# Weight prefetch into extra buffers and a re-timed schedule for the units, merge, output projection, turns and queries of token blocks 1 to 3

A Trainium2 kernel in raw Bass, reviewed for correctness before it was run.

## The reference

~~~python
import math
import jax, jax.numpy as jnp
from jax import lax
import numpy as np
D_MODEL = 1024
BATCH = 1
SEQ = 512
DEPTH = 1
HG_HEADS = 8
HG_DK = 128
HG_DV = D_MODEL // HG_HEADS
HG_KW = HG_HEADS * HG_DK
HG_VW = HG_HEADS * HG_DV
CHUNK = 64
CV_WIDTH = D_MODEL
CV_GROUPS = 8
CONV_K = 3
PROJ_WIDTHS = (HG_KW, HG_KW, HG_VW, HG_VW, CV_WIDTH, CV_WIDTH, CV_WIDTH, D_MODEL, D_MODEL)
PROJ_W = sum(PROJ_WIDTHS)
SPLIT_IDX = tuple(int(v) for v in np.cumsum(PROJ_WIDTHS)[:-1])
N_KEYS = 128
N_EXPERTS = N_KEYS * N_KEYS
PK_HEADS = 8
PK_DKEY = 256
PK_HALF = PK_DKEY // 2
PK_TOPK = 16
PEER_BLOCK = 128
PLE_DIM = 256
LN_EPS = 1e-5
RMS_EPS = 1e-6
ALPHA = (2.0 * DEPTH) ** 0.25
BETA = (8.0 * DEPTH) ** -0.25
kernel_name = "hybrid_hgrn2_shortconv_peer_deepnorm"
def layer_norm(x, g, b):
    xf = x.astype(jnp.float32)
    mu = jnp.mean(xf, axis=-1, keepdims=True)
    xc = xf - mu
    var = jnp.mean(xc * xc, axis=-1, keepdims=True)
    return (xc * lax.rsqrt(var + LN_EPS) * g.astype(jnp.float32) + b.astype(jnp.float32)).astype(x.dtype)
def hgrn2_chunkwise(q, k, v, logf):
    bsz, seq = q.shape[0], q.shape[1]
    n = seq // CHUNK
    def to_chunks(t):
        return t.astype(jnp.float32).reshape(bsz, n, CHUNK, HG_HEADS, t.shape[-1]).transpose(0, 3, 1, 2, 4)
    q, k, v, logf = to_chunks(q), to_chunks(k), to_chunks(v), to_chunks(logf)
    bcum = jnp.cumsum(logf, axis=3)
    qe = q * jnp.exp(bcum)
    ke = k * jnp.exp(-bcum)
    causal = jnp.tril(jnp.ones((CHUNK, CHUNK), dtype=bool))
    a = jnp.einsum('bhnik,bhnjk->bhnij', qe, ke)
    a = jnp.where(causal, a, 0.0)
    o_intra = jnp.einsum('bhnij,bhnjv->bhniv', a, v)
    b_last = bcum[:, :, :, -1:, :]
    k_end = k * jnp.exp(b_last - bcum)
    ds = jnp.einsum('bhnck,bhncv->bhnkv', k_end, v)
    decay = jnp.exp(b_last[:, :, :, 0, :])
    def step(state, inp):
        d, dsn = inp
        return d[..., None] * state + dsn, state
    s0 = jnp.zeros((bsz, HG_HEADS, HG_DK, HG_DV), jnp.float32)
    _, s_prev = lax.scan(step, s0, (jnp.moveaxis(decay, 2, 0), jnp.moveaxis(ds, 2, 0)))
    s_prev = jnp.moveaxis(s_prev, 0, 2)
    o_inter = jnp.einsum('bhnck,bhnkv->bhncv', qe, s_prev)
    o = o_intra + o_inter
    return o.transpose(0, 2, 3, 1, 4).reshape(bsz, seq, HG_HEADS, HG_DV)
def causal_depthwise_conv3(u, w, b):
    seq = u.shape[1]
    up = jnp.pad(u, ((0, 0), (CONV_K - 1, 0), (0, 0)))
    y = b
    for j in range(CONV_K):
        y = y + up[:, j:j + seq, :] * w[j]
    return y
def token_mixer(x, w_in, lb, hg_norm_g, conv_w, conv_b, w_branch_a, w_branch_b, w_out):
    bsz, seq = x.shape[0], x.shape[1]
    z = x @ w_in
    q, fz, iv, og, cb, cc, ch, ga, gb = jnp.split(z, SPLIT_IDX, axis=-1)
    q = q.reshape(bsz, seq, HG_HEADS, HG_DK) * (HG_DK ** -0.5)
    fz = fz.reshape(bsz, seq, HG_HEADS, HG_DK).astype(jnp.float32)
    lbh = lb.reshape(HG_HEADS, HG_DK)
    f = lbh + (1.0 - lbh) * jax.nn.sigmoid(fz)
    logf = jnp.log(f)
    kin = (1.0 - lbh) * jax.nn.sigmoid(-fz)
    v = iv.reshape(bsz, seq, HG_HEADS, HG_DV)
    o = hgrn2_chunkwise(q, kin, v, logf)
    o = o * lax.rsqrt(jnp.mean(o * o, axis=-1, keepdims=True) + RMS_EPS)
    o = o * hg_norm_g.reshape(HG_HEADS, HG_DV).astype(jnp.float32)
    o = o.reshape(bsz, seq, HG_VW).astype(x.dtype) * jax.nn.silu(og)
    yc = cb * causal_depthwise_conv3(cc * ch, conv_w, conv_b)
    merged = jax.nn.sigmoid(ga) * (o @ w_branch_a) + jax.nn.sigmoid(gb) * (yc @ w_branch_b)
    return merged @ w_out
def peer(x, w_q, sub_keys, u, v):
    bsz, seq, d = x.shape
    xt = x.reshape((bsz * seq) // PEER_BLOCK, PEER_BLOCK, d)
    def block(xb):
        tb = xb.shape[0]
        qh = (xb @ w_q).reshape(tb, PK_HEADS, 2, PK_HALF)
        s = jnp.einsum('thpd,hpkd->thpk', qh, sub_keys).astype(jnp.float32)
        s1, i1 = lax.top_k(s[:, :, 0], PK_TOPK)
        s2, i2 = lax.top_k(s[:, :, 1], PK_TOPK)
        cand = (s1[..., :, None] + s2[..., None, :]).reshape(tb, PK_HEADS, PK_TOPK * PK_TOPK)
        cidx = (i1[..., :, None] * N_KEYS + i2[..., None, :]).reshape(tb, PK_HEADS, PK_TOPK * PK_TOPK)
        top, pos = lax.top_k(cand, PK_TOPK)
        eidx = jnp.take_along_axis(cidx, pos, axis=-1)
        g = jax.nn.softmax(top, axis=-1).astype(xb.dtype)
        ue = jnp.take(u, eidx, axis=0)
        h = jax.nn.gelu(jnp.einsum('thkd,td->thk', ue, xb), approximate=False)
        ve = jnp.take(v, eidx, axis=0)
        return jnp.einsum('thk,thkd->td', g * h, ve)
    out = lax.map(block, xt)
    return out.reshape(bsz, seq, d)
def setup_inputs(seed: int = 0) -> dict:
    key = jax.random.key(seed)
    ks = jax.random.split(key, 20)
    f32 = jnp.float32
    nrm = lambda k, shape, s: jax.random.normal(k, shape, f32) * s
    return {
        "x": nrm(ks[0], (BATCH, SEQ, D_MODEL), 1.0),
        "p": nrm(ks[1], (DEPTH, BATCH, SEQ, PLE_DIM), 1.0),
        "w_in": nrm(ks[2], (DEPTH, D_MODEL, PROJ_W), D_MODEL ** -0.5),
        "lb_param": nrm(ks[3], (DEPTH + 1, HG_KW), 0.5),
        "hg_norm_g": 1.0 + nrm(ks[4], (DEPTH, HG_VW), 0.02),
        "conv_w": nrm(ks[5], (DEPTH, CONV_K, CV_WIDTH), CONV_K ** -0.5),
        "conv_b": nrm(ks[6], (DEPTH, CV_WIDTH), 0.02),
        "w_branch_a": nrm(ks[7], (DEPTH, HG_VW, D_MODEL), BETA * HG_VW ** -0.5),
        "w_branch_b": nrm(ks[8], (DEPTH, CV_WIDTH, D_MODEL), BETA * CV_WIDTH ** -0.5),
        "w_out": nrm(ks[9], (DEPTH, D_MODEL, D_MODEL), BETA * D_MODEL ** -0.5),
        "ln1_g": 1.0 + nrm(ks[10], (DEPTH, D_MODEL), 0.02),
        "ln1_b": nrm(ks[11], (DEPTH, D_MODEL), 0.02),
        "pk_w_q": nrm(ks[12], (DEPTH, D_MODEL, PK_HEADS * PK_DKEY), D_MODEL ** -0.5),
        "pk_sub_keys": nrm(ks[13], (DEPTH, PK_HEADS, 2, N_KEYS, PK_HALF), PK_HALF ** -0.5),
        "pk_u": nrm(ks[14], (DEPTH, N_EXPERTS, D_MODEL), D_MODEL ** -0.5),
        "pk_v": nrm(ks[15], (DEPTH, N_EXPERTS, D_MODEL), BETA),
        "ln2_g": 1.0 + nrm(ks[16], (DEPTH, D_MODEL), 0.02),
        "ln2_b": nrm(ks[17], (DEPTH, D_MODEL), 0.02),
        "ple_w_gate": nrm(ks[18], (DEPTH, D_MODEL, D_MODEL), D_MODEL ** -0.5),
        "ple_w_proj": nrm(ks[19], (DEPTH, PLE_DIM, D_MODEL), PLE_DIM ** -0.5),
    }
def reference(x, p, w_in, lb_param, hg_norm_g, conv_w, conv_b, w_branch_a, w_branch_b, w_out,
              ln1_g, ln1_b, pk_w_q, pk_sub_keys, pk_u, pk_v, ln2_g, ln2_b, ple_w_gate, ple_w_proj):
    lb_all = jnp.cumsum(jax.nn.softmax(lb_param.astype(jnp.float32), axis=0), axis=0)
    for i in range(DEPTH):
        mix = token_mixer(x, w_in[i], lb_all[i], hg_norm_g[i], conv_w[i], conv_b[i],
                          w_branch_a[i], w_branch_b[i], w_out[i])
        x = layer_norm(ALPHA * x + mix, ln1_g[i], ln1_b[i])
        x = layer_norm(ALPHA * x + peer(x, pk_w_q[i], pk_sub_keys[i], pk_u[i], pk_v[i]), ln2_g[i], ln2_b[i])
        x = x + jax.nn.sigmoid(x @ ple_w_gate[i]) * (p[i] @ ple_w_proj[i])
    return x
_drawn_inputs = setup_inputs
def setup_inputs(seed=0):
    import zlib
    import numpy as np
    out = dict(_drawn_inputs(seed))
    spreads = {}
    factors = {'hg_norm_g': 5.348, 'conv_b': 4.018, 'ln2_g': 3.176, 'ln2_b': 3.194}
    for name, (base, spread) in spreads.items():
        noise = np.random.default_rng([zlib.crc32(name.encode()), seed]).standard_normal(out[name].shape)
        drawn = base * np.exp(spread * noise) if base else spread * noise
        out[name] = __import__('jax').numpy.asarray(drawn.astype(out[name].dtype))
    for name, factor in factors.items():
        out[name] = (out[name] * factor).astype(out[name].dtype)
    return out
~~~

## The kernel before

This version passed the check below.

Parts that the change does not touch are left out, as marked.

~~~python
from contextlib import ExitStack
import concourse.bass as bass
import numpy as np
from concourse import mybir
P = 128
F32 = mybir.dt.float32
F32R = mybir.dt.float32r
U32 = mybir.dt.uint32
ALU = mybir.AluOpType
ACT = mybir.ActivationFunctionType
AX_X = mybir.AxisListType.X
CW = 2 * P
def build(nc, x, x_t, p_t, w_a, w_in, vec_cols, w_branch_a, w_branch_b, w_out,
          ln1_g, ln1_b, pk_w_q, sub_keys_t, pk_uv, ln2_g, ln2_b, ple_w_gate, ple_w_proj, out):
    SEQ, D = x.shape[1], x.shape[2]
    TB = SEQ // P
    KT = D // P
    HEADS = 8
    CH = 64
    PKH = sub_keys_t.shape[1] // 2
    NK = sub_keys_t.shape[2]
    TOPK = 16
    ALPHA = 2.0 ** 0.25
    LN_EPS, RMS_EPS = 1e-5, 1e-6
    PLE = p_t.shape[2] * P
    UV, DR = 6, 4
    ITEMS = TB * PKH
    BLOCK_ROWS = TOPK * PKH
    ROWS = TOPK * ITEMS
    PIECES = [(0, 1), (1, TB)]
    xf = x.rearrange("a (b p) d -> p (a b) d", p=P)
    ctx = ExitStack()
    with ctx:
        K = 1024
# ... lines 35 to 50 left out
        ycT = place("ycT", [KT, SEQ], F32, o_mix + 16 * K)
        gaT = place("gaT", [KT, SEQ], F32, o_mix + 32 * K)
        gbT = place("gbT", [KT, SEQ], F32, o_mix + 48 * K)
        xTh = place("xTh", [KT, SEQ], F32R, o_xt)
        xTl = place("xTl", [KT, SEQ], F32R, o_xt + 16 * K)
        xT = place("xT", [KT, SEQ], F32, o_xt + 16 * K)
        raw = place("raw", [4, KT, CW], F32, o_raw)
        raw_w = place("raw_w", [2, KT, CW], F32, o_w)
        raw_y = place("raw_y", [2, KT, CW], F32, o_mix + 16 * K)
        raw_g = place("raw_g", [4, KT, CW], F32, o_mix + 32 * K)
        Z_SLOT = (6, 0, 2)
        def slot(i):
            if i < 4:
                return raw[:, i]
            if i < 6:
                return raw_w[:, i - 4]
            return raw_y[:, i - 6] if i < 8 else raw_g[:, i - 8]
        raw_a = place("raw_a", [4, 2, KT, P], F32, o_raw)
        w_hi = place("w_hi", [2, KT, P], F32R, o_w)
        w_lo = place("w_lo", [2, KT, P], F32R, o_w + 8 * K)
        def scratch(name, shape, offset, dt=F32):
            return place(name, shape, dt, offset)
        e_pos = scratch("e_pos", [2, SEQ], o_mix + 32 * K)
        qe = scratch("qe", [2, SEQ], o_mix + 36 * K)
        ke = scratch("ke", [2, SEQ], o_mix + 40 * K)
        og_silu = scratch("og_silu", [2, SEQ], o_mix + 48 * K)
        vT_sb = scratch("vT_sb", [SEQ], o_mix + 52 * K)
        v_tok = scratch("v_tok", [TB, P], o_mix + 54 * K)
        k_tok = scratch("k_tok", [TB - 1, P], o_mix + 56 * K)
# ... lines 80 to 97 left out
        HW = 4 * P
# ... lines 99 to 104 left out
        ZQ = 4
# ... lines 106 to 119 left out
        NV = 2 * HEADS + HEADS + 3 * KT + KT + 2 * KT + 2 * KT
# ... lines 121 to 173 left out
        eps_ln = small("eps_ln", [2])
        psum = ctx.enter_context(nc.psum_tensor("psum", [P, 8, 512], F32))
        B = [psum[:, i, :] for i in range(8)]
        x_cur = psum[:, 2:4, :].rearrange("p a d -> p (a d)")
        def sem(name):
            return ctx.enter_context(nc.semaphore(name))
        x_in = [sem(f"x_in{b}") for b in range(TB)]
        zh_done, zl_done, zk_done = sem("zh_done"), sem("zl_done"), sem("zk_done")
        xT_in = sem("xT_in")
        yc0_step, yc0_done, mix_step = sem("yc0_step"), sem("yc0_done"), sem("mix_step")
        vecs_in = sem("vecs_in")
        first_in = [sem(f"first_in{j}") for j in range(4)]
        raw_in = [sem(f"raw_in{i}") for i in range(12)]
        consts = sem("consts")
        lb_step = sem("lb_step")
        X_PARTS = [(0, 1), (1, 2), (2, 4), (4, 6), (6, 8)]
        xt_in = [sem(f"xt_in{i}") for i in range(len(X_PARTS))]
        xh_done, xl_done = sem("xh_done"), sem("xl_done")
        hi_done, lo_done, unit_done = sem("hi_done"), sem("lo_done"), sem("unit_done")
        f_sig, lnf_done, cum_done = sem("f_sig"), sem("lnf_done"), sem("cum_done")
        mid_done, dif_done = sem("mid_done"), sem("dif_done")
        ep_done, en_done, em_done = sem("ep_done"), sem("en_done"), sem("em_done")
        qe_done, ke_done = sem("qe_done"), sem("ke_done")
        vT_done, sgo_done, ogs_done = sem("vT_done"), sem("sgo_done"), sem("ogs_done")
        ych_done, ycl_done, mixh_done = sem("ych_done"), sem("ycl_done"), sem("mixh_done")
# ... lines 199 to 227 left out
        c_mm, c_out = sem("c_mm"), sem("c_out")
        wh_done, wl_done, x2l_done = sem("wh_done"), sem("wl_done"), sem("x2l_done")
        shift_step, half_done, g_sum = sem("shift_step"), sem("half_done"), sem("g_sum")
        g_mm, g_sig, p_mm, fin_step, x3_done = sem("g_mm"), sem("g_sig"), sem("p_mm"), sem("fin_step"), sem("x3_done")
        block = ctx.enter_context(nc.Block())
        TK, TK_DIFF = 22, 17
        TK0_DIFF = 21
        STEPS = 15
        def search_rows(i):
            if i == 1:
                return [k // 3 for k in range(STEPS)]
            if i == PKH:
                return [SCORE_ROW[0] + 2 + k // 2 for k in range(STEPS)]
            return [TOPK * (i - 2) + TOPK // 2 + k for k in range(STEPS)]
        UNITS = [(sect, 2 * cp + i) for cp in range(KT // 2) for sect in (6, 5, 4) for i in range(2)]
        UNITS += [(sect, 2 * cp + i) for sect in (7, 8) for cp in range(KT // 2) for i in range(2)]
        UNIT_MM = KT
        QUERY0_ROW = {4: 0, 5: 4, 6: 14, 7: 24}
        X_UNIT = 12
        EARLY = 2
        UNIT_ROW = [[-1] * UNIT_MM] * EARLY
        UNIT_ROW += [[(UNIT_MM * n + i) * 58 // (UNIT_MM * (len(UNITS) - EARLY)) for i in range(UNIT_MM)]
                     for n in range(len(UNITS) - EARLY)]
        UNIT_ROW[EARLY] = [-1] + UNIT_ROW[EARLY][1:]
        UNIT_END = [rows[-1] for rows in UNIT_ROW]
        MERGE_ROW = [58 + n * 23 // 128 for n in range(16 * KT)]
        OUT_ROW = [83 + n * 11 // 96 for n in range(4 * (TB - 1) * KT)]
        NORM_ROW = [None] + [OUT_ROW[-1] + 1 + 2 * b for b in range(1, TB)]
        TURN_ROW = [None] + [NORM_ROW[b] + 3 for b in range(1, TB)]
        Q0 = TURN_ROW[-1] + 2
        QUERY_ROW = [[Q0 + (n * 5 // 16 if h == 0 else 6 + n * 6 // 16 if h == 1 else 17 + 14 * (h - 2) + n * 9 // 16)
                      for n in range(2 * KT)] for h in range(PKH)]
        SCORE_ROW = [QUERY_ROW[h][-1] + 2 for h in range(PKH)]
        SEARCH = [(i, search_rows(i)) for i in range(1, ITEMS)]
        def shared(r):
            b, k = divmod(r, BLOCK_ROWS)
            if b == 0:
                if r <= OUT_ROW[-1] + 3:
                    return True
                return r % 3 == 1 and 106 <= r <= 120
            if b == 1:
                return k % 2 == 0 if 4 <= k <= 30 else 30 < k <= 104 and k % 3 == 1
            return k % 4 == 0 and 4 <= k <= 30
        SHARED = [r for r in range(ROWS) if shared(r)]
        SHARED_LAG = 1
        JOBS_FIRST = OUT_ROW[-1]
        ACC_ROW = [BLOCK_ROWS * b + t for b, t in enumerate((BLOCK_ROWS - 2, 118, 44, 44))]
        def shared_to(b):
            return len([q for q in SHARED if q < BLOCK_ROWS * (b + 1)])
        def v_count(r):
            return min(r + 1, ROWS - 1) - len([q for q in SHARED if q <= r])
        def v_reader(r):
            if r in SHARED:
                return acc_step, SHARED.index(r) + 1
            return v_used, v_count(r)
        MERGE_UV, QUERY_UV = 6, (7, 8)
        MERGE_R, QUERY_R = BLOCK_ROWS - 2 - 5 * (UV + 1), QUERY_ROW[-1][-1] + 11
        def uv_slots():
            last = {i: i - UV for i in range(UV)}
            slots = []
            for r in range(ROWS):
                if r == MERGE_R:
                    last[MERGE_UV] = r - ROWS
                if r == BLOCK_ROWS:
                    del last[MERGE_UV]
                if r == QUERY_R:
                    for n, i in enumerate(QUERY_UV):
                        last[i] = n - ROWS
                s = min(last, key=last.get)
# ... lines 297 to 299 left out
        UV_SLOT = uv_slots()
# ... lines 301 to 306 left out
        FIN_TURN = 5
        FIN_GATE = [8 + n for n in range(2 * KT)]
        FIN_P = [FIN_GATE[-1] + 2 + n for n in range(4)]
        P_BANK = (6, 4)
        LAST_PARTS = [(0, 512), (512, 768), (768, 1024)]
        LAST_BANK = (2, 3, 0)
        C_ROW = [2 * BLOCK_ROWS + 46 + 2 * n for n in range(4 * KT)]
        X1_ROW = BLOCK_ROWS * (TB - 1) + 36
        HI_ROW = [ROWS - 18 + n for n in range(KT)]
        GAIN, BIAS = 3 * HEADS + 4 * KT, 3 * HEADS + 5 * KT
        GAIN1, BIAS1 = 3 * HEADS + 6 * KT, 3 * HEADS + 7 * KT
        CONSTS = 12
        STATES = 2 * TB - 3
# ... lines 320 to 328 left out
        Q, FZ, IV, OG, CB, CC, CHH, GA, GB = range(9)
        A_UNITS = 4 * HEADS
        def unit_a(h, j):
            return 4 * h + j
        Z_PARTS = [(CHH, 0), (CC, 0), (CB, 0), (CHH, 1), (CC, 1), (CB, 1), (GA, 0), (GA, 1), (GB, 0), (GB, 1)]
        Z_BANK = [0, 1, 2, 0, 1, 2, 0, 1, 2, 0]
        LOADS = [(("a", hp, j), j) for hp in range(HEADS // 2) for j in range(4)]
        LOADS += [(("z", m, i), Z_SLOT[m % 3] + i) for m in range(len(Z_PARTS)) for i in range(2)]
        LOADS += [(("branch0", n, i), (0, 2, 8, 10)[n] + i) for n in range(4) for i in range(2)]
        LOADS += [(("out0", 0, i), 4 + i) for i in range(2)]
        LOADS += [(("unit", n), n) for n in range(2)]
        LOADS += [(("out0", 1, i), 2 + i) for i in range(2)]
        LOADS += [(("query", 0, h), (4, 5, 2)[h % 3]) for h in range(PKH)]
        LOADS += [(("unit", n), n - 2 if n < 4 else (n - 2) % 3) for n in range(2, len(UNITS) // 2)]
        LOADS += [(("merge", m), m % 3) for m in range(8)]
        LOADS += [(("out", c), (c + 2) % 3) for c in range(4)]
        LOADS += [(("query", 1, h), h % 2) for h in range(PKH)]
        SLOT = dict(LOADS)
        def loaded(*name):
            names = [n for n, slot in LOADS if slot == SLOT[name]]
            return raw_in[SLOT[name]], 16 * (names.index(name) + 1)
        def blocks(pc):
            return range(*PIECES[pc])
        USES, BANK = [], []
        def use(bk, *name):
            USES.append(name)
            BANK.append(bk)
        for m in range(len(Z_PARTS)):
            if m == 5:
                use(3, "ut", 0)
# ... lines 359 to 372 left out
        UNIT_BANK = (0, 1, 4, 5)
        use(UNIT_BANK[0], "unit", 0)
        for kh in range(2):
            use(2 + kh, "turn", 0, 0, kh)
        for h in range(4):
            if h == 1:
                use(UNIT_BANK[1], "unit", 1)
            for i in range(4):
                use(2 + i % 2 if h == 0 and i >= 2 else 6 + i % 2, "query", 0, h, i)
        for r in range(UNIT_END[-1] + 1):
            for h in range(4, PKH):
                for i in range(4):
                    if r == QUERY0_ROW[h] + 2 * (i // 2):
                        use(6 + i % 2, "query", 0, h, i)
            for n in range(len(UNITS)):
                if r == UNIT_END[n]:
                    use(UNIT_BANK[n % 4], "unit", n)
        rest = [("merge", 1, c, i) for c in range(4) for i in range(4)]
        rest += [("out", 1, c, b) for c in range(4) for b in blocks(1)]
        rest += [("turn", 1, b, kh) for b in blocks(1) for kh in range(2)]
        for n, name in enumerate(rest):
            use(4 + (n + 2) % 4, *name)
        for h in range(PKH):
            for i in range(4):
                use(4 + i % 2, "query", 1, h, i)
        USE = {name: n for n, name in enumerate(USES)}
        def by_vector_engine(u):
            if u[0] == "z":
                return Z_PARTS[u[1]][0] == CC
            if u[0] == "unit":
                return UNITS[u[1]][0] in (CC, CB)
            if u[0] == "query":
                return u[1:3] == (0, 0) and u[3] >= 2
            return u[0] in ("ut", "cbt", "branch0", "mixt", "out0", "merge", "out")
        def bank(r):
            return BANK[r]
        def t_reader(r):
            vector = by_vector_engine(USES[r])
            n = len([u for u in USES[:r + 1] if by_vector_engine(u) == vector])
            return (t_dve if vector else t_act), n
        ZT = len(Z_PARTS)
        TILES = [("z", m) for m in range(ZT)] + [("branch0", 2), ("branch0", 3), ("out0", 0), ("out0", 1)]
# ... lines 415 to 424 left out
        def last_in(bk):
            return max(r for r in range(len(USES)) if bank(r) == bk)
        def chunk_end(m):
            if m < 8:
                return USE["merge", 1, m // 2, 2 * (m % 2) + 1] + 1
            return USE["out", 1, m - 8, TB - 1] + 1
        @block.sync
        def _(sp):
            def load(j, hp):
                src = w_a[j, bass.ds(hp, 1)].rearrange("a p h k n -> p (a h) k n")
                sp.dma_start(raw_a[:, j], src).then_inc(raw_in[j], 16)
            sp.dma_start(raw_a[:, 0, 0], w_a[0, 0, :, 0]).then_inc(first_in[0], 16)
            for i in range(2, len(X_PARTS)):
# ... lines 438 to 442 left out
            for j in range(4):
                sp.dma_start(raw_a[:, j, 1], w_a[j, 0, :, 1]).then_inc(raw_in[j], 16)
            sp.dma_start(x0_sb[:], xf[:, 0, :]).then_inc(x_in[0], 16)
            with sp.Fori(1, HEADS // 2) as hp:
# ... lines 447 to 449 left out
            def fetch(src, *name):
                sp.dma_start(slot(SLOT[name]), src).then_inc(raw_in[SLOT[name]], 16)
            for m, (sect, q) in enumerate(Z_PARTS):
                for i in range(2):
# ... lines 454 to 467 left out
            for n in range(2):
                fetch_pair(w_branch_b[2 * n:2 * n + 2], "branch0", 2 + n)
            sp.wait_ge(t_done, USE["z", len(Z_PARTS) - 1] + 1)
            fetch_pair(w_out[0:2], "out0", 0)
            sp.dma_start(xT[:, :, P:], x_t[:, :, P:]).then_inc(xT_in, 16)
            def unit_fetch(n):
                sect, c = UNITS[2 * n]
                fetch(w_in[sect - CB, c // 2], "unit", n)
            sp.wait_ge(t_done, USE["branch0", 0] + 1)
            unit_fetch(0)
            unit_fetch(1)
            sp.wait_ge(t_done, USE["branch0", 1] + 1)
            fetch_pair(w_out[2:4], "out0", 1)
            sp.wait_ge(zl_done, ZQ * (ZT + 2))
            for i, g in enumerate((ln1_g, ln1_b)):
                sp.dma_start(ln1[i], g[0].partition_broadcast(P).rearrange("p (k t) -> p k t", t=P)).then_inc(ln1_in, 16)
            sp.wait_ge(zl_done, ZQ * (ZT + 3))
            fetch(pk_w_q[0], "query", 0, 0)
            fetch(pk_w_q[1], "query", 0, 1)
            sp.wait_ge(zl_done, ZQ * (ZT + 4))
            sp.dma_start(keysT[:], sub_keys_t).then_inc(keys_in, 16)
            fetch(pk_w_q[2], "query", 0, 2)
            sp.wait_ge(t_done, USE["unit", 1] + 1)
            unit_fetch(2)
            for h in (3, 4, 5):
                sp.wait_ge(t_done, USE["query", 0, h - 3, 1] + 1)
                fetch(pk_w_q[h], "query", 0, h)
            sp.wait_ge(t_done, USE["unit", 3] + 1)
            unit_fetch(3)
            for h in (6, 7):
                sp.wait_ge(t_done, USE["query", 0, h - 3, 1] + 1)
                fetch(pk_w_q[h], "query", 0, h)
            def first_parts(n):
                if n < TB:
                    sp.dma_start(x_of(n), xf[:, n, :]).then_inc(x_in[n], 16)
                else:
                    sp.dma_start(ln2_gain[:], ln2_g[0].partition_broadcast(P)).then_inc(ln2_in, 16)
            for n in range(4, len(UNITS) // 2):
                if n == 4:
                    sp.wait_ge(t_done, USE["query", 0, 5, 1] + 1)
                elif n < 7:
                    sp.wait_ge(t_done, USE["unit", 2 * (n - 3) + 1] + 1)
                else:
                    sp.wait_ge(t_done, USE["unit", 2 * (n - 3) + 1] + 1)
                unit_fetch(n)
                if n == X_UNIT:
                    sp.wait_ge(t_done, USE["query", 0, PKH - 1, 1] + 1)
                if X_UNIT <= n < X_UNIT + TB:
                    first_parts(n - X_UNIT + 1)
            def tail_fetch(m, src, *name):
                if m < 3:
                    sp.wait_ge(t_done, USE["unit", len(UNITS) - 5 + 2 * m] + 1)
                else:
                    sp.wait_ge(t_done, chunk_end(m - 3))
                fetch(src, *name)
            for m in range(8):
                tail_fetch(m, (w_branch_a, w_branch_b)[m % 2][m // 2], "merge", m)
            for c in range(4):
                tail_fetch(8 + c, w_out[c], "out", c)
            def query_fetch(h):
                if h < 2:
                    sp.wait_ge(t_done, chunk_end(9 + h))
                else:
                    sp.wait_ge(t_done, USE["query", 1, h - 2, 1] + 1)
                fetch(pk_w_q[h], "query", 1, h)
            ov = out.rearrange("a (b p) d -> p (a b) d", p=P)
            def store(b):
                sp.wait_ge(x3_done, b + 1)
                sp.dma_start(ov[:, b, :], x2[:]).then_inc(stored, 16)
            def load_p(b):
                sp.dma_start(pT[:], p_t[b]).then_inc(p_in, 16)
            query_fetch(0)
            query_fetch(1)
            sp.wait_ge(t_done, chunk_end(11))
            sp.dma_start(w_ple[:], ple_w_proj).then_inc(ple_in, 16)
            sp.wait_ge(x1_done, TB)
            sp.dma_start(w_gate[:], ple_w_gate).then_inc(gate_in, 16)
            query_fetch(2)
            query_fetch(3)
            load_p(0)
            sp.wait_ge(acc_out, 2)
            sp.dma_start(ln2_bias[:], ln2_b[0].partition_broadcast(P)).then_inc(ln2_in, 16)
            query_fetch(4)
            query_fetch(5)
            query_fetch(6)
            store(0)
            load_p(1)
            query_fetch(7)
            store(1)
            load_p(2)
            store(2)
            load_p(3)
            for i, (d0, d1) in enumerate(LAST_PARTS):
                sp.wait_ge(x3_done, TB + i)
                sp.dma_start(ov[:, TB - 1, d0:d1], x2[:, d0:d1]).then_inc(stored, 16)
            sp.wait_ge(stored, 16 * (TB + len(LAST_PARTS) - 1))
        @block.gpsimd
        def _(pool):
# ... lines 566 to 581 left out
            for r in range(ROWS):
# ... lines 583 to 587 left out
                if r == MERGE_R:
                    pool.wait_ge(t_done, USE["merge", 1, 3, 3] + 1)
                elif r == QUERY_R:
                    pool.wait_ge(t_done, USE["query", 1, PKH - 1, 1] + 1)
                elif row_previous(r) is not None:
                    pool.wait_ge(*v_reader(row_previous(r)))
# ... lines 594 to 596 left out
        def _(act):
            def hi(n, s, kind_slot, half, loads):
                if isinstance(n, int) and n < 4:
                    act.wait_ge(first_in[kind_slot], 16)
                else:
                    act.wait_ge(raw_in[kind_slot], 16 * loads)
                if not (isinstance(n, int) and n < 2):
                    act.wait_ge(unit_done, n - 1)
# ... lines 605 to 715 left out
            L = HEADS // 2
# ... lines 717 to 801 left out
            def x_current(b):
# ... lines 803 to 806 left out
                else:
                    act.wait_ge(dot_done, BLOCK_ROWS * b)
                for i in range(2):
                    nc.scalar.activation(B[2 + i][:], x_of(b)[:, i * 512:(i + 1) * 512], ACT.Copy).then_inc(x1_cur, 1)
# ... lines 811 to 856 left out
            def c_copy(n):
                act.wait_ge(c_mm, n + 1)
                if n == 0:
                    act.wait_ge(t_done, USE["query", 1, PKH - 1, 1] + 1)
                i = n % 2
                nc.scalar.activation((gain_w, bias_w)[n // 2][:, i * 512:(i + 1) * 512], B[6 + i][:],
# ... lines 863 to 924 left out
        def _(dve):
            V = nc.vector
# ... lines 927 to 978 left out
            def states(g, s):
                dve.wait_ge(ds_done, g + 1)
                dve.wait_ge(em_done, g + 1)
                V.tensor_scalar(state[:, 0], B[6][:, 0:P], e_mid[:, s, 1:2], None, ALU.mult).then_inc(st_done, 1)
                for b in range(1, TB - 1):
                    dve.wait_ge(st_done, STATES * g + 2 * b - 1)
                    V.tensor_tensor(held[:], B[6][:, b * P:(b + 1) * P], state[:, b - 1], ALU.add).then_inc(st_done, 1)
                    dve.wait_ge(st_done, STATES * g + 2 * b)
                    V.tensor_scalar(state[:, b], held[:], e_mid[:, s, b + 1:b + 2], None, ALU.mult).then_inc(st_done, 1)
            def square_lo(g):
                dve.wait_ge(sqh_done, g + 1)
# ... lines 990 to 1039 left out
            def conv0(q):
                dve.wait_ge(zl_done, ZQ * len(Z_PARTS))
                r = USE["ut", q]
                dve.wait_ge(t_done, r + 1)
# ... lines 1044 to 1120 left out
            def conv_in(n):
# ... lines 1122 to 1124 left out
                dve.wait_ge(t_done, r + 1)
                dve.wait_ge(*t_reader(USE["unit", n - 2]))
                V.tensor_tensor(u[:, 2:], u[:, 2:], B[bank(r)][:, 0:SEQ - P], ALU.mult).then_inc(t_dve, 1)
                dve.wait_ge(*t_reader(r))
# ... lines 1129 to 1136 left out
            def conv_out(n):
# ... lines 1138 to 1141 left out
                V.tensor_tensor(ycT[:, c, P:], ycT[:, c, P:], B[bank(r)][:, 0:SEQ - P], ALU.mult).then_inc(t_dve, 1)
            def merge(pc, c, i):
                bs = blocks(pc)
                t = slice(bs[0] * P, (bs[-1] + 1) * P)
# ... lines 1146 to 1149 left out
                if i == 0 and c == 0:
                    dve.wait_ge(*t_reader(USE["unit", len(UNITS) - 1]))
                V.scalar_tensor_tensor(out=g, in0=g, scalar=1.0, in1=B[bank(r)][:, 0:n],
                                       op0=ALU.add, op1=ALU.mult).then_inc(t_dve, 1)
                if i >= 2:
                    k = 2 * c + i - 2
                    dve.wait_ge(*t_reader(r))
                    V.tensor_tensor(gaT[:, k, t], gaT[:, k, t], gbT[:, k, t], ALU.add).then_inc(merged, 1)
            def residual(pc, c, b):
                r = USE["out", pc, c, b]
                if c == 0:
# ... lines 1161 to 1163 left out
                V.scalar_tensor_tensor(out=xs, in0=xs, scalar=2.0 * ALPHA, in1=B[bank(r)][:, 0:CW],
                                       op0=ALU.mult, op1=ALU.add).then_inc(t_dve, 1)
            def norm_stats(src, step, ready=None):
                for i in range(2):
                    if ready:
# ... lines 1169 to 1204 left out
            def gained0():
                dve.wait_ge(ln1_in, 32)
                dve.wait_ge(t_done, USE["turn", 0, 0, 1] + 1)
                V.tensor_tensor(tiled(x0_sb[:]), tiled(x0_sb[:]), ln1[0], ALU.mult).then_inc(ln_step, 1)
                dve.wait_ge(ln_step, 3)
# ... lines 1210 to 1213 left out
            LOWEST = float(np.finfo(np.float32).min)
# ... lines 1215 to 1219 left out
            def search(i, k):
# ... lines 1221 to 1224 left out
                if k == 0:
                    dve.wait_ge(*t_reader(USE["query", min(i // PKH, 1), i % PKH, 3]))
                    for a in range(2):
                        V.max(best[:, a, 0:8], sc[:, a]).then_inc(tk, 1)
# ... lines 1229 to 1258 left out
                if k == 9:
                    dve.wait_ge(tk, base + 15)
                    V.max_index(pos[:, 8:16], top[:, 8:16], cand).then_inc(tk, 1)
                    V.tensor_scalar(top_e[:], top[:], top[:, 0:1], None, ALU.subtract).then_inc(tk, 1)
                if k == 10:
                    dve.wait_ge(tk, base + 16)
                    V.tensor_scalar(pos_hi, pos[:], 4, None, ALU.logical_shift_right).then_inc(tk, 1)
                    V.tensor_scalar(pos_lo, pos[:], TOPK - 1, None, ALU.bitwise_and).then_inc(tk, 1)
                if k == 11:
                    dve.wait_ge(tk, base + 19)
# ... lines 1269 to 1277 left out
                if k == 13:
# ... lines 1279 to 1281 left out
                    if i >= 2:
                        dve.wait_ge(coef_done, TOPK * (i - 1))
                    V.tensor_scalar(weight[:, s], top_e[:], e_rec[:, 0:1], None, ALU.mult).then_inc(weight_done, 1)
                if k == 14:
                    dve.wait_ge(tk, base + 22)
                    V.scalar_tensor_tensor(out=idx[:, s], in0=sel[:, 0], scalar=float(NK), in1=sel[:, 1],
                                           op0=ALU.mult, op1=ALU.add).then_inc(idx_done, 1)
            def search_first():
# ... lines 1290 to 1308 left out
                dve.wait_ge(tk0, 7)
                V.tensor_scalar(pos2[:, 0, 0:half], pos[:, 0:half], 3, None, ALU.logical_shift_right).then_inc(tk0, 1)
                V.tensor_scalar(pos2[:, 1, 0:half], pos[:, 0:half], half - 1, None, ALU.bitwise_and).then_inc(tk0, 1)
                def chosen(ks, n, step):
                    h4 = hot[:, 0:2 * half * n].rearrange("p (s k j) -> p s k j", s=2, k=half)
# ... lines 1314 to 1340 left out
                dve.wait_ge(tk0, 20)
                V.tensor_scalar(top_e[:], top[:], top[:, 0:1], None, ALU.subtract).then_inc(tk0, 1)
                V.max_index(pos[:, 8:16], top[:, 8:16], cand).then_inc(tk0, 1)
                dve.wait_ge(tk0, 22)
                V.tensor_scalar(pos2[:, 0, half:], pos[:, half:], 4, None, ALU.logical_shift_right).then_inc(tk0, 1)
                V.tensor_scalar(pos2[:, 1, half:], pos[:, half:], TOPK - 1, None, ALU.bitwise_and).then_inc(tk0, 1)
                chosen(slice(half, TOPK), TOPK, 24)
                dve.wait_ge(exp_done, 1)
                V.reciprocal(e_rec[:], e_sum[:]).then_inc(rec_done, 1)
                dve.wait_ge(rec_done, 1)
                V.tensor_scalar(weight[:, 0], top_e[:], e_rec[:, 0:1], None, ALU.mult).then_inc(weight_done, 1)
            def dot(r):
                if r % BLOCK_ROWS == 0:
                    dve.wait_ge(x1_cur, 2 * (r // BLOCK_ROWS) + 2)
                dve.wait_ge(*row_loaded(r))
                u = row_uv(r)[:, 0:D]
                V.tensor_tensor_reduce(u, u, x_cur[:], 1.0, 0.0, ALU.mult, ALU.add,
                                       dots[:, r % 32:r % 32 + 1]).then_inc(dot_done, 1)
            def sum_v(r):
# ... lines 1360 to 1364 left out
                if r == BLOCK_ROWS * (r // BLOCK_ROWS) or SHARED[n - 1] // BLOCK_ROWS < r // BLOCK_ROWS:
                    V.tensor_scalar(acc, v, c, None, ALU.mult).then_inc(acc_step, 1)
                else:
                    V.scalar_tensor_tensor(out=acc, in0=v, scalar=c, in1=acc, op0=ALU.mult, op1=ALU.add).then_inc(acc_step, 1)
            def fin_sum(b):
                if b > 0:
                    dve.wait_ge(stored, 16 * b)
                for i in range(2):
# ... lines 1373 to 1375 left out
                    else:
                        dve.wait_ge(v_used, v_count(BLOCK_ROWS * (b + 1) - 1))
                    V.scalar_tensor_tensor(out=x2[:, d], in0=x_of(b)[:, d], scalar=ALPHA, in1=B[i][:],
                                           op0=ALU.mult, op1=ALU.add).then_inc(acc_out, 1)
# ... lines 1380 to 1414 left out
            def last_norm():
# ... lines 1416 to 1425 left out
                dve.wait_ge(c_out, 4)
                V.tensor_scalar(bias_w[:], bias_w[:], rstd[:, 0:1], None, ALU.mult).then_inc(shift_step, 1)
                dve.wait_ge(shift_step, 1)
                V.scalar_tensor_tensor(out=gain_w[:], in0=gain_w[:], scalar=mean_var[:, 0:1], in1=bias_w[:],
                                       op0=ALU.mult, op1=ALU.subtract).then_inc(shift_step, 1)
                V.reciprocal(rstd[:, 1:2], rstd[:, 0:1]).then_inc(x2_rec, 1)
                dve.wait_ge(x2_rec, n + 1)
                V.tensor_scalar(half_rstd[:], rstd[:, 1:2], 0.5, None, ALU.mult).then_inc(half_done, 1)
            def last_shift(i):
                d0, d1 = LAST_PARTS[i]
# ... lines 1436 to 1468 left out
            def tail_row(r):
                for n, (sect, c) in enumerate(UNITS):
                    if sect == CC:
                        for j in (1, 0):
                            if r == UNIT_END[n] + 4 - j:
                                conv_tap(n, j)
                    if sect == CC and r == UNIT_END[n] + 2:
                        conv_in(n)
                    if sect == CB and r == UNIT_END[n] + 2:
                        conv_out(n)
                for n in range(16):
                    if r == MERGE_ROW[KT * n + KT - 1] + 3:
                        merge(1, n // 4, n % 4)
                for n in range(4 * (TB - 1)):
                    if r == OUT_ROW[KT * n + KT - 1] + 3:
                        residual(1, n // (TB - 1), 1 + n % (TB - 1))
                for b in range(1, TB):
                    if r == NORM_ROW[b]:
                        norm1_stats(b)
                    if r == NORM_ROW[b] + 1:
                        norm1_scale(b)
                    if r == NORM_ROW[b] + 2:
                        norm1_shift(b)
            for q in range(2):
                yc_low(q)
            zl(40)
            zl(41)
            mix0(0)
# ... lines 1497 to 1555 left out
        def _(pe):
            T = nc.tensor
# ... lines 1558 to 1560 left out
            def first_unit(bk):
# ... lines 1562 to 1571 left out
                last.then_inc(unit_done, 1)
            def unit(n, s, bk):
                pe.wait_ge(lo_done, n + 1)
                for k in range(KT):
# ... lines 1576 to 1580 left out
                last.then_inc(unit_done, 1)
            def turn(g, s):
                pe.wait_ge(vT_done, g + 1)
                if not (isinstance(g, int) and g < 1):
# ... lines 1585 to 1652 left out
            AFTER_HEADS = [(f_sig, 2 * HEADS), (qe_done, HEADS), (vT_done, HEADS), (ogs_done, HEADS),
# ... lines 1654 to 1713 left out
            def unit_mm(n, k):
                r = USE["unit", n]
                if k == 0:
                    if n == 0:
                        pe.wait_ge(xT_in, 16)
                    pe.wait_ge(*loaded("unit", n // 2))
                    t_free(r)
                half = n % 2
                last = T.matmul(B[bank(r)][:, 0:SEQ - P], slot(SLOT["unit", n // 2])[:, k, half * P:half * P + P],
                                xT[:, k, P:], start=(k == 0), stop=(k == KT - 1), skip_group_check=True)
                if k == KT - 1:
                    last.then_inc(t_done, 1)
            def merge(pc, c, i, ks=range(KT)):
                bs = blocks(pc)
                t = slice(bs[0] * P, (bs[-1] + 1) * P)
# ... lines 1729 to 1732 left out
                for k in ks:
                    if k == 0:
                        pe.wait_ge(*loaded("merge", 2 * c + ab))
                        if c == 0 and i == 2:
                            pe.wait_ge(*t_reader(USE["unit", UNITS.index((CB, KT - 1))]))
                        t_free(r)
                    last = T.matmul(B[bank(r)][:, 0:n], w[:, k, half * P:half * P + P],
                                    (oT, ycT)[ab][:, k, t], start=(k == 0), stop=(k == KT - 1), skip_group_check=True)
                    if k == KT - 1:
                        last.then_inc(t_done, 1)
            def out_chunk(pc, c, b, ks=range(KT)):
                w = slot(SLOT["out", c])
                r = USE["out", pc, c, b]
# ... lines 1746 to 1766 left out
            def query(pc, h, a, ks=range(KT)):
# ... lines 1768 to 1773 left out
                for k in ks:
                    if k == 0:
                        pe.wait_ge(*loaded("query", pc, h))
                        if h == 0 and pc > 0:
                            pe.wait_ge(*t_reader(USE["turn", pc, bs[-1], 1]))
                        t_free(r)
                    if (pc, h, a) == (0, 0, 0):
                        pe.wait_ge(*(t_reader(USE["turn", 0, 0, k // 4]) if k % 4 == 3 else (x1T_step, k - k // 4 + 1)))
                    last = T.matmul(B[bank(r)][:, 0:n], w[:, k, a * P:a * P + P], turned[:, k, :],
                                    start=(k == 0), stop=(k == KT - 1), skip_group_check=True)
# ... lines 1784 to 1797 left out
            FIRST = [min(r for r in range(BLOCK_ROWS * b, BLOCK_ROWS * (b + 1)) if r not in SHARED) for b in range(TB)]
# ... lines 1799 to 1873 left out
            def tail_row(r):
                for h in range(4, PKH):
                    if r == QUERY0_ROW[h]:
                        query(0, h, 0)
                        query(0, h, 1)
                    if r == QUERY0_ROW[h] + 2:
                        score(0, h)
                for n in range(len(UNITS)):
                    for i in range(UNIT_MM):
                        if r == UNIT_ROW[n][i]:
                            unit_mm(n, i)
                for n, t in enumerate(MERGE_ROW):
                    if r == t:
                        merge(1, n // (4 * KT), n // KT % 4, [n % KT])
                for n, t in enumerate(OUT_ROW):
                    if r == t:
                        m = n // KT
                        out_chunk(1, m // (TB - 1), 1 + m % (TB - 1), [n % KT])
                for b in range(1, TB):
                    if r == TURN_ROW[b]:
                        turn_x(1, b)
                for h in range(PKH):
                    for n, t in enumerate(QUERY_ROW[h]):
                        if r == t:
                            query(1, h, n // KT, [n % KT])
                    if r == SCORE_ROW[h]:
                        score(1, h)
            z_tile(0)
            turn(HEADS - 1, 1)
            z_tile(1)
            intra(HEADS - 1)
# ... lines 1905 to 1985 left out
def kernel(**inputs):
# ... lines 1987 to 2017 left out
    for name, a in laid.items():
        a = _np.ascontiguousarray(a)
        arrays[f"in_{name}"] = a
        args.append(nc.dram_tensor(f"in_{name}", a.shape, _mybir.dt.from_np(a.dtype), kind="ExternalInput").ap())
    out = nc.dram_tensor("out_x", inputs["x"].shape, F32, kind="ExternalOutput").ap()
# ... lines 2023 to 2026 left out
~~~

## The change

The change fetches projection weights further ahead. It borrows idle parts of `scores`, `gaT` and `gbT` as raw slots 12 to 14 and uses a four-slot ring for the later units, the merge and the output projection. The output projection now runs block by block instead of weight chunk by weight chunk, so the normalisation and turn of an early block can overlap the projection of later blocks. Unit, merge, query and search rows, the shared v rows and the extra gather slot move to fit.

~~~diff
--- before.py
+++ after.py
@@ -63,8 +63,10 @@
             if i < 4:
                 return raw[:, i]
             if i < 6:
                 return raw_w[:, i - 4]
+            if i >= 12:
+                return (scores[:, 0, :, 2 * P:], gaT[:, :, P:P + CW], gbT[:, :, P:P + CW])[i - 12]
             return raw_y[:, i - 6] if i < 8 else raw_g[:, i - 8]
         raw_a = place("raw_a", [4, 2, KT, P], F32, o_raw)
         w_hi = place("w_hi", [2, KT, P], F32R, o_w)
         w_lo = place("w_lo", [2, KT, P], F32R, o_w + 8 * K)
@@ -182,9 +184,9 @@
         xT_in = sem("xT_in")
         yc0_step, yc0_done, mix_step = sem("yc0_step"), sem("yc0_done"), sem("mix_step")
         vecs_in = sem("vecs_in")
         first_in = [sem(f"first_in{j}") for j in range(4)]
-        raw_in = [sem(f"raw_in{i}") for i in range(12)]
+        raw_in = [sem(f"raw_in{i}") for i in range(15)]
         consts = sem("consts")
         lb_step = sem("lb_step")
         X_PARTS = [(0, 1), (1, 2), (2, 4), (4, 6), (6, 8)]
         xt_in = [sem(f"xt_in{i}") for i in range(len(X_PARTS))]
@@ -236,36 +238,40 @@
         def search_rows(i):
             if i == 1:
                 return [k // 3 for k in range(STEPS)]
             if i == PKH:
-                return [SCORE_ROW[0] + 2 + k // 2 for k in range(STEPS)]
+                return [SCORE_ROW[0] + 2 + k // 3 for k in range(STEPS)]
+            if i in (PKH + 1, PKH + 2):
+                return [SCORE_ROW[i - PKH] + 2 + k * 4 // 5 for k in range(STEPS)]
             return [TOPK * (i - 2) + TOPK // 2 + k for k in range(STEPS)]
+        MERGE0 = 63
         UNITS = [(sect, 2 * cp + i) for cp in range(KT // 2) for sect in (6, 5, 4) for i in range(2)]
         UNITS += [(sect, 2 * cp + i) for sect in (7, 8) for cp in range(KT // 2) for i in range(2)]
         UNIT_MM = KT
         QUERY0_ROW = {4: 0, 5: 4, 6: 14, 7: 24}
         X_UNIT = 12
         EARLY = 2
         UNIT_ROW = [[-1] * UNIT_MM] * EARLY
-        UNIT_ROW += [[(UNIT_MM * n + i) * 58 // (UNIT_MM * (len(UNITS) - EARLY)) for i in range(UNIT_MM)]
+        UNIT_ROW += [[(UNIT_MM * n + i) * MERGE0 // (UNIT_MM * (len(UNITS) - EARLY)) for i in range(UNIT_MM)]
                      for n in range(len(UNITS) - EARLY)]
         UNIT_ROW[EARLY] = [-1] + UNIT_ROW[EARLY][1:]
         UNIT_END = [rows[-1] for rows in UNIT_ROW]
-        MERGE_ROW = [58 + n * 23 // 128 for n in range(16 * KT)]
-        OUT_ROW = [83 + n * 11 // 96 for n in range(4 * (TB - 1) * KT)]
-        NORM_ROW = [None] + [OUT_ROW[-1] + 1 + 2 * b for b in range(1, TB)]
+        MERGE_ROW = [MERGE0 + n * 24 // 128 for n in range(16 * KT)]
+        OUTS = [(c, b) for b in range(1, TB) for c in range(4)]
+        OUT_ROW = [MERGE_ROW[-1] + 2 + n // KT for n in range(len(OUTS) * KT)]
+        NORM_ROW = [None] + [OUT_ROW[4 * KT * b - 1] + 4 for b in range(1, TB)]
         TURN_ROW = [None] + [NORM_ROW[b] + 3 for b in range(1, TB)]
         Q0 = TURN_ROW[-1] + 2
-        QUERY_ROW = [[Q0 + (n * 5 // 16 if h == 0 else 6 + n * 6 // 16 if h == 1 else 17 + 14 * (h - 2) + n * 9 // 16)
-                      for n in range(2 * KT)] for h in range(PKH)]
+        QUERY_ROW = [[Q0 + (n * 5 // 16 if h == 0 else 6 + n * 6 // 16 if h == 1 else 17 + n * 9 // 16)
+                      if h < 3 else 123 + 14 * (h - 2) + n * 9 // 16 for n in range(2 * KT)] for h in range(PKH)]
         SCORE_ROW = [QUERY_ROW[h][-1] + 2 for h in range(PKH)]
         SEARCH = [(i, search_rows(i)) for i in range(1, ITEMS)]
         def shared(r):
             b, k = divmod(r, BLOCK_ROWS)
             if b == 0:
                 if r <= OUT_ROW[-1] + 3:
                     return True
-                return r % 3 == 1 and 106 <= r <= 120
+                return r % 3 == 1 and 109 <= r <= 121
             if b == 1:
                 return k % 2 == 0 if 4 <= k <= 30 else 30 < k <= 104 and k % 3 == 1
             return k % 4 == 0 and 4 <= k <= 30
         SHARED = [r for r in range(ROWS) if shared(r)]
@@ -280,9 +286,9 @@
             if r in SHARED:
                 return acc_step, SHARED.index(r) + 1
             return v_used, v_count(r)
         MERGE_UV, QUERY_UV = 6, (7, 8)
-        MERGE_R, QUERY_R = BLOCK_ROWS - 2 - 5 * (UV + 1), QUERY_ROW[-1][-1] + 11
+        MERGE_R, QUERY_R = BLOCK_ROWS - 2 - 4 * (UV + 1), QUERY_ROW[-1][-1] + 11
         def uv_slots():
             last = {i: i - UV for i in range(UV)}
             slots = []
             for r in range(ROWS):
@@ -338,11 +344,14 @@
         LOADS += [(("out0", 0, i), 4 + i) for i in range(2)]
         LOADS += [(("unit", n), n) for n in range(2)]
         LOADS += [(("out0", 1, i), 2 + i) for i in range(2)]
         LOADS += [(("query", 0, h), (4, 5, 2)[h % 3]) for h in range(PKH)]
-        LOADS += [(("unit", n), n - 2 if n < 4 else (n - 2) % 3) for n in range(2, len(UNITS) // 2)]
-        LOADS += [(("merge", m), m % 3) for m in range(8)]
-        LOADS += [(("out", c), (c + 2) % 3) for c in range(4)]
+        RING = (0, 1, 2, 12)
+        AHEAD = (12, 13, 14)
+        LOADS += [(("unit", n), (AHEAD + RING[:3] + AHEAD)[n - 2] if n < 11 else RING[(n - 11) % 4])
+                  for n in range(2, len(UNITS) // 2)]
+        LOADS += [(("merge", m), RING[(m + 1) % 4]) for m in range(8)]
+        LOADS += [(("out", c), RING[(c + 1) % 4]) for c in range(4)]
         LOADS += [(("query", 1, h), h % 2) for h in range(PKH)]
         SLOT = dict(LOADS)
         def loaded(*name):
             names = [n for n, slot in LOADS if slot == SLOT[name]]
@@ -387,10 +396,13 @@
             for n in range(len(UNITS)):
                 if r == UNIT_END[n]:
                     use(UNIT_BANK[n % 4], "unit", n)
         rest = [("merge", 1, c, i) for c in range(4) for i in range(4)]
-        rest += [("out", 1, c, b) for c in range(4) for b in blocks(1)]
-        rest += [("turn", 1, b, kh) for b in blocks(1) for kh in range(2)]
+        for b in range(1, TB):
+            rest += [("out", 1, c, b) for c in range(4)]
+            if b > 1:
+                rest += [("turn", 1, b - 1, kh) for kh in range(2)]
+        rest += [("turn", 1, TB - 1, kh) for kh in range(2)]
         for n, name in enumerate(rest):
             use(4 + (n + 2) % 4, *name)
         for h in range(PKH):
             for i in range(4):
@@ -486,48 +498,48 @@
             fetch(pk_w_q[1], "query", 0, 1)
             sp.wait_ge(zl_done, ZQ * (ZT + 4))
             sp.dma_start(keysT[:], sub_keys_t).then_inc(keys_in, 16)
             fetch(pk_w_q[2], "query", 0, 2)
-            sp.wait_ge(t_done, USE["unit", 1] + 1)
-            unit_fetch(2)
+            for n in range(2, 5):
+                unit_fetch(n)
             for h in (3, 4, 5):
                 sp.wait_ge(t_done, USE["query", 0, h - 3, 1] + 1)
                 fetch(pk_w_q[h], "query", 0, h)
+            sp.wait_ge(t_done, USE["unit", 1] + 1)
+            unit_fetch(5)
             sp.wait_ge(t_done, USE["unit", 3] + 1)
-            unit_fetch(3)
+            unit_fetch(6)
             for h in (6, 7):
                 sp.wait_ge(t_done, USE["query", 0, h - 3, 1] + 1)
                 fetch(pk_w_q[h], "query", 0, h)
             def first_parts(n):
                 if n < TB:
                     sp.dma_start(x_of(n), xf[:, n, :]).then_inc(x_in[n], 16)
                 else:
                     sp.dma_start(ln2_gain[:], ln2_g[0].partition_broadcast(P)).then_inc(ln2_in, 16)
-            for n in range(4, len(UNITS) // 2):
-                if n == 4:
+            for n in range(7, len(UNITS) // 2):
+                if n == 7:
                     sp.wait_ge(t_done, USE["query", 0, 5, 1] + 1)
-                elif n < 7:
-                    sp.wait_ge(t_done, USE["unit", 2 * (n - 3) + 1] + 1)
                 else:
-                    sp.wait_ge(t_done, USE["unit", 2 * (n - 3) + 1] + 1)
+                    sp.wait_ge(t_done, USE["unit", 2 * (n - (6 if n < 15 else 4)) + 1] + 1)
                 unit_fetch(n)
                 if n == X_UNIT:
                     sp.wait_ge(t_done, USE["query", 0, PKH - 1, 1] + 1)
                 if X_UNIT <= n < X_UNIT + TB:
                     first_parts(n - X_UNIT + 1)
             def tail_fetch(m, src, *name):
-                if m < 3:
-                    sp.wait_ge(t_done, USE["unit", len(UNITS) - 5 + 2 * m] + 1)
+                if m < 4:
+                    sp.wait_ge(t_done, USE["unit", len(UNITS) - 7 + 2 * m] + 1)
                 else:
-                    sp.wait_ge(t_done, chunk_end(m - 3))
+                    sp.wait_ge(t_done, chunk_end(m - 4))
                 fetch(src, *name)
             for m in range(8):
                 tail_fetch(m, (w_branch_a, w_branch_b)[m % 2][m // 2], "merge", m)
             for c in range(4):
                 tail_fetch(8 + c, w_out[c], "out", c)
             def query_fetch(h):
                 if h < 2:
-                    sp.wait_ge(t_done, chunk_end(9 + h))
+                    sp.wait_ge(t_done, chunk_end((11, 8)[h]))
                 else:
                     sp.wait_ge(t_done, USE["query", 1, h - 2, 1] + 1)
                 fetch(pk_w_q[h], "query", 1, h)
             ov = out.rearrange("a (b p) d -> p (a b) d", p=P)
@@ -535,11 +547,10 @@
                 sp.wait_ge(x3_done, b + 1)
                 sp.dma_start(ov[:, b, :], x2[:]).then_inc(stored, 16)
             def load_p(b):
                 sp.dma_start(pT[:], p_t[b]).then_inc(p_in, 16)
+            query_fetch(1)
             query_fetch(0)
-            query_fetch(1)
-            sp.wait_ge(t_done, chunk_end(11))
             sp.dma_start(w_ple[:], ple_w_proj).then_inc(ple_in, 16)
             sp.wait_ge(x1_done, TB)
             sp.dma_start(w_gate[:], ple_w_gate).then_inc(gate_in, 16)
             query_fetch(2)
@@ -1478,11 +1489,11 @@
                         conv_out(n)
                 for n in range(16):
                     if r == MERGE_ROW[KT * n + KT - 1] + 3:
                         merge(1, n // 4, n % 4)
-                for n in range(4 * (TB - 1)):
+                for n, (c, b) in enumerate(OUTS):
                     if r == OUT_ROW[KT * n + KT - 1] + 3:
-                        residual(1, n // (TB - 1), 1 + n % (TB - 1))
+                        residual(1, c, b)
                 for b in range(1, TB):
                     if r == NORM_ROW[b]:
                         norm1_stats(b)
                     if r == NORM_ROW[b] + 1:
@@ -1886,10 +1897,9 @@
                     if r == t:
                         merge(1, n // (4 * KT), n // KT % 4, [n % KT])
                 for n, t in enumerate(OUT_ROW):
                     if r == t:
-                        m = n // KT
-                        out_chunk(1, m // (TB - 1), 1 + m % (TB - 1), [n % KT])
+                        out_chunk(1, *OUTS[n // KT], [n % KT])
                 for b in range(1, TB):
                     if r == TURN_ROW[b]:
                         turn_x(1, b)
                 for h in range(PKH):
~~~

## The check

The check is the build for the chip, then a run in the instruction-level simulator with its race detector on. The run must end, and the outputs must be finite and agree with the reference within bounds. The ways it can end:

A. it passes
B. a data race: two accesses to the same memory (SBUF, PSUM or DRAM) that nothing orders, a PSUM bank conflict among them
C. a semaphore race: a wait that different increments can meet, or an increment or clear that is not ordered with a wait and can change what the wait sees
D. deadlock or hang: instructions wait on each other for ever, whether the build finds the cycle, the simulator stops, or the run times out
E. NaN or inf turns up in an output or on the way
F. wrong values: finite, but they differ from the reference by more than the check allows
G. a read of memory that was never written or still holds another tile's data, or an access out of bounds
H. the build refuses the kernel: no space, an operand or instruction that the hardware rules do not allow, or a check of the builder such as low-precision accumulation
I. the chip stops the program with an error

## The review, before the run

**Slots.**
- Units 5 to 19 each wait for the previous reader of their slot. Unit 8 (slot 12, held by pair 2) waits for unit 5, unit 11 (slot 0, pair 5) for unit 11, and unit 15 (slot 0, pair 11) for unit 23.
- Merge 0 to 3 wait for units 33, 35, 37 and 39, which are pairs 16 to 19 on slots 1, 2, 12 and 0. Merge 4 onwards and the out chunks wait for `chunk_end(m - 4)`, the same ring slot.
- Query 1 replaces out 0 after `chunk_end(8)`. Query 0 replaces out 3 after `chunk_end(11)`, and that wait still precedes the `w_ple` load.
- Per-slot order in `LOADS` matches the fetch order, so the `raw_in` counts hold.

**Borrowed memory.**
- Units 2 to 4 load after `zl_done` reaches `ZQ * (ZT + 4)`, so `raw_g` under `gaT`/`gbT` has been split.
- Slots 13 and 14 are last read by units 19 and 21, and the GA and GB gates start at units 24 and 32.
- Slot 12 is last read by out 2, before any `score(1, h)`.
- The placement of `scores` is not shown. Its left half already serves block 0 and the author skips it, so it looks consistent.

**Search and queries.** Items 8, 9 and 10 run in rows 116–120, 123–134 and 137–148, without overlap and before their gathers. The `coef_done` waits are met. The extra gather slot is used at rows 98 to 126, before it is dropped at 128.

**Order of `USES` against PE order: least trusted.** `t_done` is one counter. Every reader waits for `USE[...] + 1`, so `USES` must list work in exactly the order in which PE issues it.

- `MERGE_ROW[-1]` is 63 + 127·24//128 = 86. `OUT_ROW` therefore starts at 88 with one chunk per row: block 1 at 88–91, block 2 at 92–95, block 3 at 96–99.
- `NORM_ROW` is `OUT_ROW[4 * KT * b - 1] + 4` = 95, 99, 103. `TURN_ROW` is 98, 102, 106.
- In `tail_row`, PE issues out(b3) c0, c1 and c2 at rows 96, 97 and 98, then `turn_x(1, 1)` at row 98, then c3 at row 99.
- The new `rest` lists out(b2), then turn 1, then all of out(b3).

Number `rest` from 0. Turn 1 is 24 and 25 (banks 6 and 7). Out(b3) is 26 to 29 (banks 4, 5, 6, 7). On PE the increments reach 25 at c0, 26 at c1, 27 at c2, 28 and 29 at the two halves of turn 1, and 30 at c3.

- ACT's copy of turn 1, half 0 waits for 25. C0 satisfies it, so ACT reads bank 6 while it still holds out(b2) c0.
- ACT's copy of half 1 waits for 26. C1 satisfies it, so ACT reads bank 7 before PE has transposed anything into it.
- PE's half 1 transposes wait only for the listed previous user of bank 7, entry 21, which DVE reads. The wait at c2 covers ACT's half 0 copy only. Nothing orders ACT's read of bank 7 with PE's write of bank 7.
- Turn 1, half 0 overwrites c2's sum in bank 6 before `residual(1, 2, 3)` reads it. That read waits for 29, so it is ordered but gets the wrong data. Block 1's turned activations and block 3's residual are both wrong.

The Trainium skill's PSUM page says that readers and writers of a bank must be guarded by semaphores. Here the semaphore counts the wrong instruction.

**Possible deadlock.** C2 on PE waits for ACT's turn 1 copy as the previous reader of bank 6. DVE's row 99 `residual(1, 0, 3)` waits for 27, which is c2. If ACT reaches its copy only after something DVE does beyond that point (dot 100, or `norm1_stats(2)` in row 99), the three engines stop. ACT's row order is not shown. With a copy at row 98 or 99 behind an already issued dot, it gets through and the bank 7 race follows.

Numerics and shapes are otherwise unchanged. `slot(12..14)` gives `[P, KT, CW]` views, as the DMA and the matmuls need.

Chances: A 5%, B 54%, C 3%, D 25%, E 1%, F 9%, G 1%, H 1%, I 1%.

Forecast: B

## The result

The version failed with a data race.

~~~text
PsumBankConflict: PSUM bank conflict (core 0): PE WRITE(psum) and the earlier Activation READ(psum) both use PSUM bank 7, partitions 0-31, and nothing orders them: the earlier instruction is Activation instruction #507 and engine PE is only synchronized with Activation instructions through #506. Two engines may not access one 2048-byte PSUM bank within the same 32-partition quadrant at the same time, reads included and whether or not their bytes overlap (here partitions 0-127 on Activation and 0-127 on PE): the bank is one single-ported RAM per partition and the hardware does not arbitrate. On trn2 the NEFF runs to completion and NRT reports TRAINIUM_NC_ERROR_TYPE_PSUM_COLLISION (NRT_EXEC_COMPLETED_WITH_ERR, code 1004), a colliding read can return corrupted data and a colliding Activation or DVE write is mostly dropped; measured for every pairing of a PE write, an Activation read or write and a DVE read or write in one block, clean across quadrants and across banks. Order the two with a semaphore wait, or put them on different banks. (neuron-cc's scheduler fences such pairs, in a pass concourse does not run; Tile serializes the accesses to each PSUM bank.)
Prior Instruction I-3568 : ACT Activation wait:S[t_done]>=122 out=[dt.float32@oT_51_set+2176:[[4096, 128], [512, 4], [1, 128]]] in=[dt.float32@psum_set+3584:[[4096, 128], [1, 512]], 0, 1, 0] func=ActivationFunctionType.Copy  update:S[t_act]++1
Current Instruction I-12547 :  PE Matmult wait:S[t_dve]>=54 out=[dt.float32@psum_set+3584:[[4096, 128], [1, 128]]] in=[dt.float32@ident_111_set:[[128, 128], [1, 128]], dt.float32@x1_sb_50_set+512:[[3072, 128], [1, 128]]] start_tensor_calc=True stop_tensor_calc=True is_transpose=True tile_size=(128, 128) tile_position=(0, 0) 
~~~

## The repair

A later version passed the same check. Against the failing version:

~~~diff
--- before.py
+++ after.py
@@ -391,23 +391,21 @@
         for r in range(UNIT_END[-1] + 1):
             for h in range(4, PKH):
                 for i in range(4):
                     if r == QUERY0_ROW[h] + 2 * (i // 2):
                         use(6 + i % 2, "query", 0, h, i)
             for n in range(len(UNITS)):
                 if r == UNIT_END[n]:
                     use(UNIT_BANK[n % 4], "unit", n)
         rest = [("merge", 1, c, i) for c in range(4) for i in range(4)]
-        for b in range(1, TB):
-            rest += [("out", 1, c, b) for c in range(4)]
-            if b > 1:
-                rest += [("turn", 1, b - 1, kh) for kh in range(2)]
-        rest += [("turn", 1, TB - 1, kh) for kh in range(2)]
+        for r in range(OUT_ROW[0], TURN_ROW[-1] + 1):
+            rest += [("out", 1, *OUTS[n]) for n in range(len(OUTS)) if r == OUT_ROW[KT * n + KT - 1]]
+            rest += [("turn", 1, b, kh) for b in range(1, TB) for kh in range(2) if r == TURN_ROW[b]]
         for n, name in enumerate(rest):
             use(4 + (n + 2) % 4, *name)
         for h in range(PKH):
             for i in range(4):
                 use(4 + i % 2, "query", 1, h, i)
         USE = {name: n for n, name in enumerate(USES)}
         def by_vector_engine(u):
             if u[0] == "z":
                 return Z_PARTS[u[1]][0] == CC
~~~

## Why

`t_done` is one counter that PE raises once per finished entry of `USES`. A reader waits for its own index plus one, and the bank also comes from the place in the list (`use(4 + (n + 2) % 4, *name)`). The waits are right only if `USES` follows the order in which PE issues the work.

The change broke that order in one place. `MERGE_ROW[-1]` is 63 + 127·24//128 = 86, so `OUT_ROW` runs from row 88, one chunk per row. Block 3's chunks c0 to c3 fall in rows 96 to 99. `NORM_ROW[1]` is 91 + 4 = 95 and `TURN_ROW[1]` is 98. PE's `tail_row` handles out chunks before turns within a row, so it issues c0, c1, c2, turn 1 half 0, turn 1 half 1, c3. The new loop lists `("turn", 1, b - 1, kh)` before all four of block 3's chunks. Before the change every turn row came after `OUT_ROW[-1]`, so the list was right.

The message fixes the numbers:
- ACT's read of bank 7 goes to `oT_51_set+2176`, which is 4·512 + 128. If that place is viewed as `[KT, SEQ]`, this is half 1 of block 1.
- It waits for `t_done` 122, so its index is 121. It is entry 25 of `rest`, so `rest` starts at 96.
- After block 2's chunks PE's count is 120. C0 makes it 121, c1 122, c2 123, half 0 124, half 1 125 and c3 126.

C1 therefore satisfies ACT's wait for 122, and ACT reads bank 7 while it still holds block 2's c1 sum. PE's colliding transpose reads `x1_sb_50_set+512`, the first piece of block 1's second half. The one wait printed with it is `t_dve` 54. That fits the listed previous user of bank 7, entry 21, which is read by DVE: 2 z tiles, 12 uses taken from the total, 16 units, 2 queries, 16 merges and 6 out chunks make 54. Nothing makes this transpose wait for ACT's copy.

PE being synchronised with ACT through #506 fits c2's wait. C2 is entry 28 in bank 6, whose listed previous user is turn 1 half 0. The lines of `t_free` are left out, so this is inferred.

Wrong data lies behind the race too. ACT's half 0 copy passes at 121 and reads block 2's c0 sum. Half 0's transposes then overwrite c2's sum in bank 6, and `residual(1, 2, 3)` waits for 125, after that overwrite. The checker stopped at the bank conflict, so no run compared these values.

The repair replaces only the construction of `rest`. It walks the rows, adds the chunks that end in each row and then that row's turns, which is PE's own order. Entries 24 to 29 become c0, c1, c2, half 0, half 1, c3, in banks 6, 7, 4, 5, 6, 7. Half 1 now waits for 125, the count PE reaches when that half is done. Its previous user in bank 6 is c0, issued earlier. Waits, banks and issue order agree again, so this is a cure and not a silencing of the check.

No line of the repair touches the extra slots, the ring, the fetch waits, the search rows or the gather slot. Their lines stayed as they were, though the count that `chunk_end(8)` yields moves with the list from 123 to 121, and the later version passed.

The evidence does not settle whether the failing order would also have hung further on.

## On a chip

It would do harm: the PSUM page says that colliding accesses to one bank and quadrant raise `PSUM_COLLISION` and that a colliding read mostly returns wrong data. Even without an overlap in time the printed order gives wrong numbers, because c2's sum in bank 6 is overwritten before its residual reads it, and ACT's half 0 copy is let through before the transposes it should read. The second part rests on the code, with `t_free` inferred; no chip run is shown.

## The review in hindsight

The review was right in both cause and letter. The deciding step was to test the premise that "`USES` must list work in exactly the order in which PE issues it" with real row numbers: turn 1 at row 98, between c2 and c3 of block 3, against a list that puts it before c0. It then predicted the reported pair exactly: ACT's half 1 read of bank 7 let through by c1, PE's transposes waiting only on the DVE reader at entry 21, and c2's wait covering only the half 0 copy.

The deadlock branch, given 25%, did not come first: PE got past c2 and reached the half 1 transposes. It depended on ACT's row order, which is left out, and the review said so.

## What to carry to other kernels

When one counter serves a list of uses, each waited for by its index, check the list against the producer's actual issue order after every change of schedule, ties within a row included. A change that interleaves two kinds of work which used to follow each other is the place to write both orders side by side. Where they differ, follow each reader's wait to the instruction that satisfies it and each writer's wait to the bank user it really covers. Building the list from the same rows that drive the producer, as the repair does, helps to keep the two together; the order within a row must still be written the same way in both.
